# A change to a kernel

A Trainium2 kernel in Tile for eight cores. Each change is traced through the code before it is run; then its result is given, and at the end why.

## The inputs

From the reference program:

~~~python
D_MODEL = 1024
BATCH = 1
SEQ = 1024
DEPTH = 1
ATT_GROUPS = ((128, 1), (512, 4), (2048, 16))
ATT_HEADS_PER_GROUP = 4
ATT_HEADS = ATT_HEADS_PER_GROUP * len(ATT_GROUPS)
ATT_HEAD_DIM = 128
ATT_BLOCK = 128
ATT_W = ATT_HEADS * ATT_HEAD_DIM
ATT_OUT_W = ATT_HEADS_PER_GROUP * ATT_HEAD_DIM
RET_HEADS = 4
RET_QK_DIM = D_MODEL // RET_HEADS
RET_V_DIM = 2 * D_MODEL // RET_HEADS
RET_QK_W = RET_HEADS * RET_QK_DIM
RET_V_W = RET_HEADS * RET_V_DIM
RET_CHUNK = 128
D_FF = 4 * D_MODEL
IN_SPLITS = (ATT_W, ATT_W, ATT_W, RET_QK_W, RET_QK_W, RET_V_W, RET_V_W, D_MODEL, D_MODEL)
IN_W = sum(IN_SPLITS)
EPS = 1e-6
kernel_name = 'hybrid_dilated_attention_retention_block'
_drawn_inputs = setup_float32
def setup_float32(seed: int = 0) -> dict:
    key = jax.random.key(0)
    ks = jax.random.split(key, 14)
    def nrm(k, shape, scale):
        return scale * jax.random.normal(k, shape, jnp.float32)
    return {
        'x': nrm(ks[0], (BATCH, SEQ, D_MODEL), 1.0),
        'norm1_g': 1.0 + nrm(ks[1], (DEPTH, D_MODEL), 0.02),
        'w_in': nrm(ks[2], (DEPTH, D_MODEL, IN_W), D_MODEL ** -0.5),
        'q_norm_g': 1.0 + nrm(ks[3], (DEPTH, ATT_HEADS, ATT_HEAD_DIM), 0.02),
        'k_norm_g': 1.0 + nrm(ks[4], (DEPTH, ATT_HEADS, ATT_HEAD_DIM), 0.02),
        'ret_gn_g': 1.0 + nrm(ks[5], (DEPTH, RET_V_W), 0.02),
        'ret_gn_b': nrm(ks[6], (DEPTH, RET_V_W), 0.02),
        'w_proj_a': nrm(ks[7], (DEPTH, ATT_OUT_W, D_MODEL), ATT_OUT_W ** -0.5),
        'w_proj_b': nrm(ks[8], (DEPTH, RET_V_W, D_MODEL), RET_V_W ** -0.5),
        'w_out': nrm(ks[9], (DEPTH, D_MODEL, D_MODEL), D_MODEL ** -0.5),
        'norm2_g': 1.0 + nrm(ks[10], (DEPTH, D_MODEL), 0.02),
        'w_up': nrm(ks[11], (DEPTH, D_MODEL, D_FF), D_MODEL ** -0.5),
        'w_down': nrm(ks[12], (DEPTH, D_FF, D_MODEL), D_FF ** -0.5),
    }
def setup_float32(seed=0):
    import zlib
    import numpy as np
    out = dict(_drawn_inputs(seed))
    spreads = {}
    factors = {'norm1_g': 3.518,
     'q_norm_g': 8.0,
     'k_norm_g': 8.0,
     'ret_gn_g': 8.0,
     'ret_gn_b': 8.0,
     'norm2_g': 11.417}
    for name, (base, spread) in spreads.items():
        noise = np.random.default_rng([zlib.crc32(name.encode()), seed]).standard_normal(out[name].shape)
        drawn = base * np.exp(spread * noise) if base else spread * noise
        out[name] = jnp.asarray(drawn.astype(out[name].dtype))
    for name, factor in factors.items():
        out[name] = (out[name] * factor).astype(out[name].dtype)
    return out
def setup_inputs():
    return {k: jnp.asarray(v).astype(jnp.bfloat16) for k, v in setup_float32(0).items()}
~~~

## The kernel

This version passes the check below.

~~~python
import numpy as np
import ml_dtypes
import concourse.bass as bass
from concourse import mybir
BF = mybir.dt.bfloat16
F32 = mybir.dt.float32
ALU = mybir.AluOpType
ACT = mybir.ActivationFunctionType
EPS = 1e-6
P = 128
NEG = -1.0e30
MANUAL = {mybir.EngineType.PE}
LNEXP = "natural_log_exp_and_others"
GROUPS = [list(range(8))]
def input_shard_spec():
    return {"x": (None, ("core_a", "core_b", "hbm"), None)}
def _att_bias():
    i = np.arange(128)[:, None].astype(np.float64)
    j = np.arange(128)[None, :].astype(np.float64)
    out = np.zeros((4, 128, 3, 256), np.float32)
    for p in range(4):
        for g, dil in enumerate((1, 4, 16)):
            slope = 2.0 ** (-8.0 * (g * 4 + p + 1) / 12.0)
            for kb in range(2):
                d = i - j + (128 if kb == 0 else 0)
                if g < 2:
                    ok = (d >= 0) & (d <= 128)
                    b = -slope * d * dil
                else:
                    ok = (d >= 0) & (d % 4 == 0)
                    b = -slope * d * 4
                out[p, :, g, kb * 128:(kb + 1) * 128] = np.where(ok, b, NEG)
    return out.reshape(4, 128, 768)
def _ret_table():
    b = np.arange(128)[:, None].astype(np.float64)
    c = np.arange(1024)[None, :].astype(np.float64)
    out = np.zeros((4, 128, 1024), np.float64)
    for p in range(4):
        lg = np.log(1.0 - 2.0 ** (-5.0 - p))
        d = c - b
        out[p] = np.where(d >= 0, np.exp(lg * np.maximum(d, 0.0)), 0.0) / 16.0
    return out.astype(ml_dtypes.bfloat16)
def _consts():
    eye = np.eye(128, dtype=np.float32)
    E = np.zeros((128, 4, 224), np.float32)
    for r in range(4):
        for i in range(r, 128, 4):
            E[i, r, 96 + (i - r) // 4] = 1.0
    H = np.zeros((128, 516), np.float32)
    for l in range(128):
        H[l, 4 * l + 3] = 1.0
    return np.concatenate([eye, E.reshape(128, 896), H], axis=1).astype(ml_dtypes.bfloat16)
def kernel(tc, ins, outs):
    nc = tc.nc
    out = outs[0]
    x = ins["x"][0]
    w_in = ins["w_in"][0].rearrange("(k p) c -> p k c", p=P)
    wproja = ins["w_proj_a"][0].rearrange("(k p) c -> p k c", p=P)
    wprojb = ins["w_proj_b"][0].rearrange("(k p) c -> p k c", p=P)
    wout_d = ins["w_out"][0].rearrange("(k p) c -> p k c", p=P)
    wup_d = ins["w_up"][0].rearrange("(k p) c -> p k c", p=P)
    wdn_d = ins["w_down"][0].rearrange("(k p) c -> p k c", p=P)
    c_bias = nc.inline_tensor(_att_bias(), name="c_bias")
    c_ret = nc.inline_tensor(_ret_table(), name="c_ret")
    c_mat = nc.inline_tensor(_consts(), name="c_mat")
    pid = nc.partition_id()
    odd = pid % 2
    spid = nc.sync.partition_id()
    pair = nc.sync.snap(spid // 2, min_val=0, max_val=3)
    s_odd = nc.sync.snap(spid % 2, min_val=0, max_val=1)
    s_even = nc.sync.snap(1 - s_odd, min_val=0, max_val=1)
    o_pair = nc.sync.snap(pair & (s_odd * 3), min_val=0, max_val=3)
    e_pair = nc.sync.snap(pair & (s_even * 3), min_val=0, max_val=3)
    vec, act, pe, pool, sp = nc.vector, nc.scalar, nc.tensor, nc.gpsimd, nc.sync
    def bank(ps, tag, dtype=F32, name=None):
        n = 512 if dtype == F32 else 1024
        return ps.tile([P, n], dtype, tag=tag, name=name or tag)
    with tc.sbuf_pool(name="base", bufs=1, side="left") as base, \
            tc.sbuf_pool(name="wlate", bufs=1, side="left") as wl:
        ident = base.tile([P, 128], BF, name="ident")
        ones = base.tile([P, 128], BF, name="ones")
        sr = base.tile([P, 16, 512], BF, name="sr")
        send = sr[:, 0:8, :]
        recv = sr[:, 8:16, :]
        gat = sr[:].rearrange("p (r a) f -> p r (a f)", a=2)
        pre = tc.sbuf_pool(name="pre", bufs=1, side="right")
        pre_ = pre.__enter__()
        x_own = pre_.tile([P, 1024], BF, name="x_own")
        xT_own = base.tile([P, 8, 128], BF, name="xT_own")
        xg_own = base.tile([P, 8, 128], BF, name="xg_own")
        prow = base.tile([16, 128], BF, name="prow")
        pcol = base.tile([P, 16], F32, name="pcol")
        g2T = base.tile([P, 8, 128], BF, name="g2T")
        epst = base.tile([P, 1], F32, name="epst")
        sp.dma_start(out=x_own[:], in_=x)
        act.dma_start(out=ident[:], in_=c_mat[:, 0:128])
        for i, nm in enumerate(("norm1_g", "norm2_g")):
            act.dma_start(out=prow[8 * i:8 * i + 8, :], in_=ins[nm][0].rearrange("(k p) -> k p", p=P))
        vec.memset(ones[:], 1.0)
        vec.memset(epst[:], EPS)
        act.preload_act_table_set(LNEXP)
        wout = wl.tile([P, 8, 1024], BF, name="wout")
        XT = wl.tile([P, 16, 512], BF, name="XT")
        W3 = wl.tile([P, 24, 512], BF, name="W3")
        wup0 = wl.tile([P, 8, 512], BF, name="wup0")
        wup = [wup0[:], W3[:, 0:8, :], W3[:, 8:16, :], W3[:, 16:24, :], XT[:, 0:8, :], XT[:, 8:16, :]]
        xg_all = XT[:].rearrange("p (r a) b -> p r (a b)", a=2)
        xT = XT[:].rearrange("p (r a) (k t) -> p r (a k) t", a=2, k=4)
        wsl = W3[:].rearrange("p a b -> p (a b)").rearrange("p (s k c) -> p s k c", s=12, k=8)
        ret_cols = [(4608 + 128 * i, 256) for i in range(2)] + [(5632 + 128 * i, 256) for i in range(2)] \
            + [(8704 + 128 * i, 512) for i in range(4)] + [(6656 + 128 * i, 512) for i in range(4)]
        att_cols = [(1536 * (n % 2) + 512 * (n // 2), 128) for n in range(6)] + [(10752 + 128 * i, 256) for i in range(2)] \
            + [(8704 + 384, 512)] + [(3072 + 512 * g, 128) for g in range(3)]
        qrow = base.tile([6, 128], BF, name="qrow")
        def load_qk_norm():
            for m, nm in ((0, "q_norm_g"), (1, "k_norm_g")):
                sp.dma_start(out=qrow[3 * m:3 * m + 3, :],
                             in_=ins[nm][0].rearrange("(g h) d -> g h d", h=4)[:, bass.ds(pair, 1), :].rearrange("g h d -> (g h) d"))
        def load_slice(i):
            (ra, rs_), (aa, as_) = ret_cols[i], att_cols[i]
            col = (s_even * ra + e_pair * rs_ + s_odd * aa + o_pair * as_).with_bounds(max_val=12672)
            return sp.dma_start(out=wsl[:, i, :, :], in_=w_in[:, :, bass.ds(col, 128)])
        load_qk_norm()
        for i in range(2):
            load_slice(i)
        def load_up(i):
            sp.dma_start(out=wup[i], in_=wup_d[:, :, i * 512:(i + 1) * 512])
        def prefetch():
            sp.dma_start(out=wgb[:], in_=w_in[:, :, 11776:12800])
            sp.dma_start(out=wpa[:], in_=wproja)
            sp.dma_start(out=wpb[:, 0:8, :], in_=wprojb[:, 0:8, :])
            sp.dma_start(out=wpb[:, 8:16, :], in_=wprojb[:, 8:16, :])
            sp.dma_start(out=wout[:], in_=wout_d)
            load_up(0)
        def after(later, earlier):
            tc.add_manual_dep(later.ins, earlier.ins.name,
                              mybir.DependencyInfo(mybir.DependencyClass.Sync, mybir.DependencyReason.DATA), reason="queue order")
        mark = base.tile([P, 1], F32, name="mark")
        so = base.tile([P, 2], F32, name="so")
        ro = base.tile([P, 1], F32, name="ro")
        with tc.psum_pool(name="preps", bufs=1) as pps, \
                tc.manual_schedule(engines=MANUAL):
            xn_own = pre_.tile([P, 1024], BF, name="xn_own")
            tg = bank(pps, "tg", BF)
            pe.transpose(tg[:, 0:16], prow[0:16, :], ident[0:16, 0:16])
            vec.tensor_copy(out=pcol[:], in_=tg[:, 0:16])
            pool.tensor_copy(out=g2T[:], in_=pcol[:, 8:16].unsqueeze(2).to_broadcast([P, 8, 128]))
            j1 = pre_.tile([P, 512], BF, name="j1")
            j2 = pre_.tile([P, 512], BF, name="j2")
            act.activation(out=j1[:], in_=x_own[:, 0:512], func=ACT.Square, accum_out=so[:, 0:1])
            vec.tensor_tensor_reduce(out=j2[:], in0=x_own[:, 512:1024], in1=x_own[:, 512:1024], scale=1.0 / 1024, scalar=EPS,
                                     op0=ALU.mult, op1=ALU.add, accum_out=so[:, 1:2])
            act.activation(out=ro[:], in_=so[:, 0:1], func=ACT.Ln, scale=1.0 / 1024, bias=so[:, 1:2])
            act.activation(out=ro[:], in_=ro[:], func=ACT.Exp, scale=-0.5)
            tr = bank(pps, "tr", BF)
            for k in range(8):
                pe.transpose(tr[:, k * 128:(k + 1) * 128], x_own[:, k * 128:(k + 1) * 128], ident[:])
            for hk in range(2):
                vec.tensor_scalar(out=xn_own[:, 512 * hk:512 * hk + 512], in0=x_own[:, 512 * hk:512 * hk + 512],
                                  scalar1=ro[:], scalar2=None, op0=ALU.mult)
            for hk in range(2):
                tp = bank(pps, f"tp{hk}", BF)
                for k in range(4):
                    kk = 4 * hk + k
                    pe.transpose(tp[:, k * 128:(k + 1) * 128], xn_own[:, kk * 128:(kk + 1) * 128], ident[:])
                vec.tensor_tensor(out=xg_own[:, 4 * hk:4 * hk + 4, :], in0=tp[:, 0:512].rearrange("p (k t) -> p k t", k=4),
                                  in1=pcol[:, 4 * hk:4 * hk + 4].unsqueeze(2).to_broadcast([P, 4, 128]), op=ALU.mult)
            act.copy(out=xT_own[:].rearrange("p k t -> p (k t)"), in_=tr[:])
        pre.__exit__(None, None, None)
        right = tc.sbuf_pool(name="wproj", bufs=1, side="right")
        wp = right.__enter__()
        wpa = wp.tile([P, 4, 1024], BF, name="wpa")
        wpb = wp.tile([P, 16, 1024], BF, name="wpb")
        wgb = wp.tile([P, 8, 1024], BF, name="wgb")
        xg_flat = xg_own[:].rearrange("p k t -> p (k t)")
        with tc.manual_schedule(engines={mybir.EngineType.Pool}), \
                tc.collective(replica_groups=GROUPS, shared_outs=[xg_all], sems=2) as cc:
            incs = [cc.remote_dma_broadcast_einops(xg_all[:, :, 512 * i:512 * i + 512], xg_flat[:, 512 * i:512 * i + 512],
                                                   remote_sem=cc.sems[i], repeat="R p f -> S p R f") for i in range(2)]
            first = pool.memset(mark[:], 0.0)
            for i in range(2):
                cc.wait_inc(cc.sems[i], incs[i], acquire=[xg_all[:, :, 512 * i:512 * i + 512]])
        for i in range(2, 12):
            after(load_slice(i), first)
        lnexp_after, pre_silu = [], []
        def nosync(later, earlier):
            tc.add_manual_dep(later.ins, earlier.ins.name,
                              mybir.DependencyInfo(mybir.DependencyClass.NoSync, mybir.DependencyReason.DATA), reason="table order")
        def rsqrt(dst, src, bias=0.0):
            a = act.activation(out=dst, in_=src, func=ACT.Ln, bias=bias)
            e = act.activation(out=dst, in_=dst, func=ACT.Exp, scale=-0.5)
            pre_silu.append(e)
            for p_ in lnexp_after:
                nosync(a, p_)
        def drive(units, *steps):
            for u in units:
                u()
                for g in steps:
                    next(g, None)
        def drain(g):
            for _ in g:
                pass
        def first_units(units):
            for lo, hi in ((0, 4), (4, 8)):
                for pt, lhs, rhs in units:
                    for k in range(lo, hi):
                        pe.matmul(pt, lhsT=lhs(k), rhs=rhs(k), start=(k == 0), stop=(k == 7))
        def q4(ap):
            return ap.rearrange("p (c t) -> p c t", c=4)
        def gate_b(ps, tags, between=()):
            pts = []
            for hb in range(2):
                pt = bank(ps, tags[hb])
                for c in range(4):
                    for k in range(8):
                        ct = 4 * hb + c
                        pe.matmul(pt[:, c * 128:(c + 1) * 128], lhsT=wgb[:, k, ct * 128:(ct + 1) * 128], rhs=xg_own[:, k, :],
                                  start=(k == 0), stop=(k == 7))
                pts.append(pt)
                for f in between[hb:hb + 1]:
                    f()
            for hb in range(2):
                act.activation(out=sgb[:, 4 * hb:4 * hb + 4, :], in_=q4(pts[hb][:]), func=ACT.Sigmoid)
        sgb = base.tile([P, 8, 128], BF, name="sgb")
        def retention():
            with tc.sbuf_pool(name="ret", bufs=1, side="left") as ar, \
                    tc.sbuf_pool(name="rwork", bufs=2, side="left") as wk_, \
                    tc.psum_pool(name="rps", bufs=1) as ps:
                rt = ar.tile([P, 1024], BF, name="rt")
                gnG = ar.tile([P, 512], BF, name="gnG")
                gnB = ar.tile([P, 512], BF, name="gnB")
                sp.dma_start(out=rt[:], in_=c_ret[bass.ds(pair, 1), :, :].rearrange("a p c -> (a p) c"))
                sp.dma_start(out=gnG[:], in_=ins["ret_gn_g"][0:1, bass.ds(pair * 512, 512)].to_broadcast([P, 512]))
                sp.dma_start(out=gnB[:], in_=ins["ret_gn_b"][0:1, bass.ds(pair * 512, 512)].to_broadcast([P, 512]))
                prefetch()
                qT = ar.tile([P, 2, 1024], BF, name="qT")
                kT = ar.tile([P, 2, 1024], BF, name="kT")
                v = ar.tile([P, 8, 512], BF, name="v")
                sgt = ar.tile([P, 8, 512], BF, name="sgt")
                G2 = ar.tile([P, 8, 512], BF, name="G2")
                sT = [ar.tile([P, (8 - j) * 128], BF, name=f"sT{j}") for j in range(8)]
                class PS:
                    def tile(self, shape, dtype, tag=None, name=None):
                        return ps.tile(shape, dtype, tag=tag, name=name, bufs={"tp": 2, "mm": 3, "o": 3}[tag])
                psx = PS()
                sched = tc.manual_schedule(engines=MANUAL)
                sched.__enter__()
                def run_T(group, split=False):
                    units = []
                    for dst, w, d, h in group:
                        pt = bank(psx, "mm")
                        units.append((pt[:], (lambda k, w=w, d=d: wsl[:, w + d, k, :]), (lambda k, h=h: xT[:, 4 * h:4 * h + 4, k, :])))
                    if split:
                        first_units(units)
                    else:
                        for pt, lhs, rhs in units:
                            for k in range(8):
                                pe.matmul(pt, lhsT=lhs(k), rhs=rhs(k), start=(k == 0), stop=(k == 7))
                    for (pt, _, _), (dst, w, d, h) in zip(units, group):
                        if h == 0:
                            act.copy(out=dst[:, d, h * 512:(h + 1) * 512], in_=pt)
                        else:
                            vec.tensor_copy(out=dst[:, d, h * 512:(h + 1) * 512], in_=pt)
                def proj_v(t):
                    pt = bank(psx, "mm")
                    for k in range(8):
                        pe.matmul(pt[:], lhsT=xT[:, t, k, :], rhs=wsl[:, 8:12, k, :],
                                  start=(k == 0), stop=(k == 7))
                    act.copy(out=v[:, t, :], in_=pt[:])
                silus = []
                def proj_g(t):
                    pt = bank(psx, "mm")
                    n = 384 if t < 4 else 512
                    for k in range(8):
                        pe.matmul(pt[:, 0:n], lhsT=xT[:, t, k, :], rhs=wsl[:, 4:4 + n // 128, k, :],
                                  start=(k == 0), stop=(k == 7))
                    silus.append(act.activation(out=sgt[:, t, 0:n], in_=pt[:, 0:n], func=ACT.Silu))
                    pool.tensor_tensor(out=G2[:, t, 0:n], in0=sgt[:, t, 0:n], in1=gnB[:, 0:n], op=ALU.mult)
                    pool.tensor_tensor(out=sgt[:, t, 0:n], in0=sgt[:, t, 0:n], in1=gnG[:, 0:n], op=ALU.mult)
                    if n < 512:
                        pool.tensor_copy(out=G2[:, t, n:512], in_=gnB[:, n:512])
                        pool.tensor_copy(out=sgt[:, t, n:512], in_=gnG[:, n:512])
                def qk(j):
                    for h in range(j // 4, 2):
                        q0 = max(j, 4 * h) * 128
                        n = (h + 1) * 512 - q0
                        pt = bank(psx, "mm")
                        for d in range(2):
                            pe.matmul(pt[:, 0:n], lhsT=kT[:, d, j * 128:(j + 1) * 128], rhs=qT[:, d, q0:q0 + n],
                                      start=(d == 0), stop=(d == 1))
                        o = q0 - j * 128
                        vec.tensor_tensor(out=sT[j][:, o:o + n], in0=pt[:, 0:n], in1=rt[:, o:o + n], op=ALU.mult)
                def av(i):
                    o = bank(psx, "o")
                    for j in range(i + 1):
                        pe.matmul(o[:], lhsT=sT[j][:, (i - j) * 128:(i - j + 1) * 128], rhs=v[:, j, :],
                                  start=(j == 0), stop=(j == i))
                    st = wk_.tile([P, 6], F32, tag="st", name="st")
                    mv = wk_.tile([P, 2], F32, tag="mv", name="mv")
                    rs = wk_.tile([P, 1], F32, tag="rs", name="rs")
                    nm = wk_.tile([P, 1], F32, tag="nm", name="nm")
                    vec.bn_stats(out=st[:], in_=o[:])
                    vec.bn_aggr(out=mv[:], in_=st[:])
                    rsqrt(rs[:], mv[:, 1:2], epst[:])
                    vec.tensor_scalar(out=nm[:], in0=mv[:, 0:1], scalar1=rs[:], scalar2=-1.0, op0=ALU.mult, op1=ALU.mult)
                    nr = wk_.tile([P, 512], BF, tag="nr", name="nr")
                    act.activation(out=nr[:], in_=o[:], func=ACT.Identity, bias=nm[:], scale=rs[:])
                    t1 = wk_.tile([P, 512], BF, tag="t1", name="t1")
                    vec.tensor_tensor(out=t1[:], in0=nr[:], in1=sgt[:, i, :], op=ALU.mult)
                    t2 = wk_.tile([P, 512], BF, tag="t2", name="t2")
                    vec.tensor_tensor(out=t2[:], in0=t1[:], in1=G2[:, i, :], op=ALU.add)
                    def fin():
                        tp = bank(psx, "tp", BF)
                        for c in range(4):
                            pe.transpose(tp[:, c * 128:(c + 1) * 128], t2[:, c * 128:(c + 1) * 128], ident[:])
                        vec.tensor_copy(out=send[:, i, :], in_=tp[:, 0:512])
                    return fin
                def avs(chunks):
                    f = []
                    for i in chunks:
                        f.append(av(i))
                        yield
                        if len(f) > (1 if i < 5 else 2):
                            f.pop(0)()
                    for n in f[:-1]:
                        yield
                        n()
                    gate_b(psx, ("mm", "mm"), f[-1:])
                tu = [(dst, w, d, h) for dst, w in ((qT, 0), (kT, 2)) for d in range(2) for h in range(2)]
                run_T(tu[:2], split=True)
                for u in tu[2:]:
                    run_T([u])
                load_up(1)
                for t in range(8):
                    proj_g(t)
                    qk(t)
                load_up(2)
                pre = act.preload_act_table_set(LNEXP)
                for si in silus:
                    nosync(pre, si)
                lnexp_after.append(pre)
                g = avs(range(8))
                proj_v(0)
                drive([lambda t=t: proj_v(t) for t in range(1, 8)], g)
                drain(g)
                lnexp_after.clear()
                lnexp_after.clear()
                sched.__exit__(None, None, None)
        def attention():
            with tc.sbuf_pool(name="att", bufs=1, side="left") as ar, \
                    tc.sbuf_pool(name="awork", bufs=2, side="left") as wk_, \
                    tc.psum_pool(name="aps", bufs=1) as ps:
                bias = ar.tile([P, 3, 256], F32, name="bias")
                cm = ar.tile([P, 1412], BF, name="cm")
                sp.dma_start(out=cm[:], in_=c_mat[:, 128:1540])
                sp.dma_start(out=bias[:].rearrange("p g c -> p (g c)"), in_=c_bias[bass.ds(pair, 1), :, :].rearrange("a p c -> (a p) c"))
                prefetch()
                E = cm[:, 0:896].rearrange("p (r c) -> p r c", r=4)
                H = cm[:, 896:1412]
                qT = [ar.tile([P, 1024], BF, name=f"qT{g}") for g in range(3)]
                kT = [ar.tile([P, 1024], BF, name=f"kT{g}") for g in range(3)]
                va = ar.tile([P, 8, 128], BF, name="va")
                vb = ar.tile([P, 8, 256], BF, name="vb")
                xS_t = ar.tile([P, 8, 512], BF, name="xS")
                xS = [a.rearrange("p k (r l) -> p k r l", r=4) for a in (recv, xS_t[:])]
                gqk = ar.tile([P, 6], F32, name="gqk")
                class PS:
                    def tile(self, shape, dtype, tag=None, name=None):
                        return ps.tile(shape, dtype, tag=tag, name=name, bufs={"g": 3, "mm": 3, "o": 1, "den": 1}[tag])
                psx = PS()
                sched = tc.manual_schedule(engines=MANUAL)
                sched.__enter__()
                fins, tags = [], ["mm", "mm", "mm", "o", "den"] * 3
                def proj_qk(units):
                    us = []
                    for h, g, m in units:
                        pt = bank(psx, tags.pop(0))
                        us.append((pt[:], (lambda k, g=g, m=m: wsl[:, 2 * g + m, k, :]), (lambda k, h=h: xT[:, 4 * h:4 * h + 4, k, :])))
                    first_units(us)
                    for (pt, _, _), (h, g, m) in zip(us, units):
                        sq = wk_.tile([P, 512], BF, tag="sq", name="sq", bufs=3)
                        act.activation(out=sq[:], in_=pt, func=ACT.Square)
                        def fin(pt=pt, sq=sq, h=h, g=g, m=m):
                            sp_ = bank(psx, "g")
                            pe.matmul(sp_[:], lhsT=ones[:], rhs=sq[:], start=True, stop=True)
                            rr = wk_.tile([P, 512], F32, tag="f", name="rr", bufs=3)
                            act.activation(out=rr[:], in_=sp_[:], func=ACT.Ln, scale=1.0 / 128, bias=epst[:])
                            act.activation(out=rr[:], in_=rr[:], func=ACT.Exp, scale=-0.5)
                            vec.scalar_tensor_tensor(out=(qT, kT)[m][g][:, h * 512:(h + 1) * 512], in0=pt, scalar=gqk[:, 3 * m + g:3 * m + g + 1],
                                                     in1=rr[:], op0=ALU.mult, op1=ALU.mult)
                        fins.append(fin)
                    while len(fins) > 2:
                        fins.pop(0)()
                def tok_s(ap, h, r):
                    return ap[:, h * 512:(h + 1) * 512].rearrange("p (l r) -> p l r", r=4)[:, :, r]
                def proj_va(t):
                    pt = bank(psx, "mm")
                    for k in range(8):
                        pe.matmul(pt[:, 0:128], lhsT=xT[:, t, k, :], rhs=wsl[:, 9, k, :], start=(k == 0), stop=(k == 7))
                    vec.tensor_copy(out=va[:, t, :], in_=pt[:, 0:128])
                def proj_vb(t):
                    pt = bank(psx, "mm")
                    h, r = t // 4, t % 4
                    for k in range(8):
                        pe.matmul(pt[:, 0:256], lhsT=xS[h][:, k, r, :],
                                  rhs=wsl[:, 10:12, k, :], start=(k == 0), stop=(k == 7))
                    vec.tensor_copy(out=vb[:, t, :], in_=pt[:, 0:256])
                def soft(h):
                    mA = wk_.tile([P, 4], BF, tag="mA", name="mA")
                    mB = wk_.tile([P, 4], BF, tag="mB", name="mB")
                    sA, sB = [], []
                    for u in range(4):
                        c = 4 * h + u
                        nA = 128 if c == 0 else 256
                        k0 = 0 if c == 0 else (c - 1) * 128
                        pt = bank(psx, "g")
                        pe.matmul(pt[:, 0:nA], lhsT=qT[0][:, c * 128:(c + 1) * 128], rhs=kT[0][:, k0:k0 + nA], start=True, stop=True)
                        s = wk_.tile([P, 256], F32, tag=f"sA{u}", name="sA", bufs=1)
                        vec.tensor_tensor_reduce(out=s[:, 0:nA], in0=pt[:, 0:nA], in1=bias[:, 0, 256 - nA:256], scale=1.0, scalar=NEG,
                                                 op0=ALU.add, op1=ALU.max, accum_out=mA[:, u:u + 1])
                        sA.append((s, nA))
                        nB = 128 * (h + 1)
                        pt = bank(psx, "g")
                        for g in (1, 2):
                            if h == 0:
                                keys = tok_s(kT[g], 0, u)
                            else:
                                keys = kT[g][:].rearrange("p (l r) -> p l r", r=4)[:, :, u]
                            pe.matmul(pt[:, (g - 1) * nB:g * nB], lhsT=tok_s(qT[g], h, u), rhs=keys, start=True, stop=True)
                        s = wk_.tile([P, 512], F32, tag=f"sB{u}", name="sB", bufs=1)
                        vec.tensor_tensor_reduce(out=s[:, 0:2 * nB].rearrange("p (g n) -> p g n", g=2),
                                                 in0=pt[:, 0:2 * nB].rearrange("p (g n) -> p g n", g=2),
                                                 in1=bias[:, 1:3, 256 - nB:256], scale=1.0, scalar=NEG,
                                                 op0=ALU.add, op1=ALU.max, accum_out=mB[:, u:u + 1])
                        sB.append((s, nB))
                        yield
                    pm = bank(psx, "g")
                    for r in range(4):
                        for j in range(4):
                            pe.matmul(pm[:, r:r + 1], lhsT=E[:, r, 96 - 32 * j:224 - 32 * j], rhs=mA[:, j:j + 1],
                                      start=(j == 0), stop=(j == 3))
                    for j in range(4):
                        for r in range(4):
                            o = 3 - r + 128 * j
                            pe.matmul(pm[:, 4 + j:5 + j], lhsT=H[:, o:o + 128], rhs=mB[:, r:r + 1],
                                      start=(r == 0), stop=(r == 3))
                    nM = wk_.tile([P, 8], F32, tag="nM", name="nM")
                    vec.tensor_tensor(out=nM[:, 0:4], in0=pm[:, 0:4], in1=mB[:], op=ALU.max)
                    vec.tensor_tensor(out=nM[:, 4:8], in0=pm[:, 4:8], in1=mA[:], op=ALU.max)
                    nN = wk_.tile([P, 8], F32, tag="nN", name="nN")
                    vec.tensor_scalar(out=nN[:], in0=nM[:], scalar1=-1.0, scalar2=None, op0=ALU.mult)
                    yield
                    oT = bank(psx, "o")
                    dn = bank(psx, "den")
                    pts = []
                    for u in range(4):
                        s, nA = sA[u]
                        pA = wk_.tile([P, 256], BF, tag="pA", name="pA")
                        act.activation(out=pA[:, 0:nA], in_=s[:, 0:nA], func=ACT.Exp, bias=nN[:, 4 + u:5 + u])
                        s, nB = sB[u]
                        pB = wk_.tile([P, 512], BF, tag="pB", name="pB")
                        act.activation(out=pB[:, 0:2 * nB], in_=s[:, 0:2 * nB], func=ACT.Exp, bias=nN[:, u:u + 1])
                        tp = bank(psx, "g", BF)
                        n = 0
                        for b in range(nA // 128):
                            pe.transpose(tp[:, n * 128:(n + 1) * 128], pA[:, b * 128:(b + 1) * 128], ident[:])
                            n += 1
                        for b in range(2 * nB // 128):
                            pe.transpose(tp[:, n * 128:(n + 1) * 128], pB[:, b * 128:(b + 1) * 128], ident[:])
                            n += 1
                        pT = wk_.tile([P, 768], BF, tag=f"pT{u}", name="pT", bufs=1)
                        vec.tensor_copy(out=pT[:, 0:n * 128], in_=tp[:, 0:n * 128])
                        pts.append((pT, nA // 128, nB // 128))
                        yield
                    def acc(dst, lhsA, lhsB):
                        for u in range(4):
                            pT, a, _ = pts[u]
                            c = 4 * h + u
                            for b in range(a):
                                pe.matmul(dst[:, u * 128:(u + 1) * 128], lhsT=lhsA(c - (a - 1) + b), rhs=pT[:, b * 128:(b + 1) * 128],
                                          start=(u == 0 and b == 0), stop=False, skip_group_check=True)
                            if u % 2 == 1:
                                yield
                        for u in range(4):
                            pT, a, nb = pts[u]
                            for g in range(2):
                                for b in range(nb):
                                    n = a + g * nb + b
                                    pe.matmul(dst[:].rearrange("p (l r) -> p l r", r=4)[:, :, u],
                                              lhsT=lhsB(4 * b + u, g),
                                              rhs=pT[:, n * 128:(n + 1) * 128], start=False, stop=(g == 1 and b == nb - 1),
                                              skip_group_check=True)
                            if u % 2 == 1:
                                yield
                    yield from acc(dn, lambda kb: ones[:], lambda kt, g: ones[:])
                    rc = wk_.tile([P, 512], F32, tag="f", name="rc", bufs=3)
                    act.activation(out=rc[:], in_=dn[:], func=ACT.Ln)
                    act.activation(out=rc[:], in_=rc[:], func=ACT.Exp, scale=-1.0)
                    yield from acc(oT, lambda kb: va[:, kb, :], lambda kt, g: vb[:, kt, g * 128:(g + 1) * 128])
                    vec.tensor_tensor(out=send[:, 4 * h:4 * h + 4, 0:128], in0=oT[:].rearrange("p (s t) -> p s t", s=4),
                                      in1=rc[:].rearrange("p (s t) -> p s t", s=4), op=ALU.mult)
                def gate(h, j):
                    pt = bank(psx, "mm")
                    for k in range(8):
                        pe.matmul(pt[:], lhsT=wsl[:, 6 + j, k, :], rhs=xT[:, 4 * h:4 * h + 4, k, :], start=(k == 0), stop=(k == 7))
                    z = wk_.tile([P, 512], F32, tag="f", name="z", bufs=3)
                    vec.tensor_scalar(out=z[:], in0=pt[:], scalar1=-80.0, scalar2=None, op0=ALU.max)
                    act.activation(out=z[:], in_=z[:], func=ACT.Exp, scale=-1.0)
                    act.activation(out=z[:], in_=z[:], func=ACT.Ln, bias=1.0)
                    dst = send[:, 4 * h:4 * h + 4, 128 + 128 * j:256 + 128 * j]
                    sg = wk_.tile([P, 512], BF, tag="sq", name="sg", bufs=3)
                    act.activation(out=sg[:], in_=z[:], func=ACT.Exp, scale=-1.0)
                    if j < 2:
                        vec.tensor_copy(out=dst, in_=sg[:].rearrange("p (s t) -> p s t", s=4))
                    else:
                        vec.tensor_tensor(out=dst, in0=pt[:].rearrange("p (s t) -> p s t", s=4),
                                          in1=sg[:].rearrange("p (s t) -> p s t", s=4), op=ALU.mult)
                def gq_prep():
                    tp = bank(psx, "g", BF)
                    pe.transpose(tp[:, 0:6], qrow[0:6, :], ident[0:6, 0:6])
                    vec.tensor_scalar(out=gqk[:, 0:3], in0=tp[:, 0:3], scalar1=128.0 ** -0.5, scalar2=None, op0=ALU.mult)
                    vec.tensor_copy(out=gqk[:, 3:6], in_=tp[:, 3:6])
                pool.memset(send[:, 4:8, 384:512], 1.0)
                for h in range(2):
                    for k in range(8):
                        pool.tensor_copy(out=xS[h][:, k, :, :].rearrange("p r (R l) -> p R l r", R=4),
                                         in_=xT[:, 4 * h:4 * h + 4, k, :].rearrange("p R (l r) -> p R l r", r=4))
                qu = [(h, n // 2, n % 2) for n in range(6) for h in range(2)]
                proj_qk(qu[:2])
                gq_prep()
                for u in qu[2:]:
                    proj_qk([u])
                load_up(1)
                g0, g1 = soft(0), soft(1)
                fins.pop(0)()
                proj_vb(0)
                fins.pop(0)()
                proj_vb(1)
                drive([lambda t=t: proj_vb(t) for t in range(2, 4)] +
                      [lambda t=t: (proj_va(2 * t), proj_va(2 * t + 1)) for t in range(2)], g0)
                gate(0, 0)
                next(g0)
                drive([lambda h=h, j=j: gate(h, j) for h, j in ((1, 0), (0, 1), (1, 1))], g0)
                load_up(2)
                next(g0)
                for _ in range(4):
                    next(g0)
                    next(g0)
                    next(g1)
                gate(0, 2)
                drain(g0)
                next(g1)
                drive([lambda t=t: (proj_vb(t), proj_va(t)) for t in range(4, 8)], g1)
                drain(g1)
                gate_b(psx, ("g", "g"))
                sched.__exit__(None, None, None)
        ss = base.tile([P, 8], F32, name="ss")
        for role in tc.Switch(odd, 2):
            (retention, attention)[role]()
        with tc.sbuf_pool(name="post", bufs=1, side="left") as po, tc.psum_pool(name="tps", bufs=8) as tps:
            wup += [po.tile([P, 8, 512], BF, name=f"wup{i}")[:] for i in range(6, 8)]
            wd = [po.tile([P, 32, 512], BF, name="wd0")]
            with tc.manual_schedule(engines={mybir.EngineType.Pool}), \
                    tc.collective(replica_groups=GROUPS, shared_outs=[recv], sems=1) as cc:
                (rsem,) = cc.sems
                inc = cc.remote_dma_broadcast_einops(recv, send, remote_sem=rsem, rearrange="R p S f -> S p R f")
                cc.wait_inc(rsem, inc, acquire=[recv])
                late = [pool.dma_start(out=wup[i], in_=wup_d[:, :, i * 512:(i + 1) * 512]) for i in range(3, 7)]
            w7 = sp.dma_start(out=wup[7], in_=wup_d[:, :, 7 * 512:8 * 512])
            after(w7, late[0])
            for i in range(2):
                after(sp.dma_start(out=wd[0][:, 16 * i:16 * i + 16, :], in_=wdn_d[:, 16 * i:16 * i + 16, 0:512]), late[0])
            rpair = recv.rearrange("p (h o) f -> p h o f", o=2)
            gr = po.tile([P, 4, 128], BF, name="gr")
            vec.tensor_tensor(out=gr[:], in0=rpair[:, :, 0, 384:512], in1=rpair[:, :, 1, 384:512], op=ALU.mult)
            yT = po.tile([P, 8, 128], BF, name="yT")
            for hb in range(2):
                pA, pB = bank(tps, "t"), bank(tps, "t")
                for c in range(4):
                    ct = 4 * hb + c
                    for k in range(4):
                        pe.matmul(pA[:, c * 128:(c + 1) * 128], lhsT=wpa[:, k, ct * 128:(ct + 1) * 128], rhs=recv[:, 2 * k + 1, 0:128],
                                  start=(k == 0), stop=(k == 3))
                t1 = po.tile([P, 4, 128], F32, tag="y1", name="y1")
                for i in range(2):
                    vec.tensor_tensor(out=t1[:, 2 * i:2 * i + 2, :], in0=q4(pA[:])[:, 2 * i:2 * i + 2, :],
                                      in1=recv[:, 2 * (2 * hb + i) + 1, 128:384].rearrange("p (a b) -> p a b", a=2), op=ALU.mult)
                for c in range(4):
                    ct = 4 * hb + c
                    for k in range(16):
                        pe.matmul(pB[:, c * 128:(c + 1) * 128], lhsT=wpb[:, k, ct * 128:(ct + 1) * 128],
                                  rhs=recv[:, 2 * (k // 4), (k % 4) * 128:(k % 4 + 1) * 128] if k % 4 < 3 else gr[:, k // 4, :],
                                  start=(k == 0), stop=(k == 15))
                t2 = po.tile([P, 4, 128], F32, tag="y2", name="y2")
                vec.tensor_tensor(out=t2[:], in0=q4(pB[:]), in1=sgb[:, 4 * hb:4 * hb + 4, :], op=ALU.mult)
                vec.tensor_tensor(out=yT[:, 4 * hb:4 * hb + 4, :], in0=t1[:], in1=t2[:], op=ALU.add)
            right.__exit__(None, None, None)
            with tc.sbuf_pool(name="late", bufs=1, side="right") as la:
                wd.append(la.tile([P, 32, 512], BF, name="wd1"))
                for i in range(2):
                    sp.dma_start(out=wd[1][:, 16 * i:16 * i + 16, :], in_=wdn_d[:, 16 * i:16 * i + 16, 512:1024])
                hT = la.tile([P, 32, 128], BF, name="hT")
                x2T = la.tile([P, 8, 128], BF, name="x2T")
                xg2 = la.tile([P, 8, 128], BF, name="xg2")
                xps = [bank(tps, "t"), bank(tps, "t")]
                for kh in range(2):
                    for hb in range(2):
                        for c in range(4):
                            ct = 4 * hb + c
                            for k in range(4 * kh, 4 * kh + 4):
                                pe.matmul(xps[hb][:, c * 128:(c + 1) * 128], lhsT=wout[:, k, ct * 128:(ct + 1) * 128], rhs=yT[:, k, :],
                                          start=(k == 0 and c == 0), stop=(k == 7), skip_group_check=True)
                for hb in range(2):
                    s = slice(4 * hb, 4 * hb + 4)
                    vec.tensor_tensor(out=x2T[:, s, :], in0=q4(xps[hb][:]), in1=xT_own[:, s, :], op=ALU.add)
                    vec.tensor_tensor(out=xg2[:, s, :], in0=x2T[:, s, :], in1=g2T[:, s, :], op=ALU.mult)
                o_sb = la.tile([P, 1024], BF, name="o_sb")
                x2 = la.tile([P, 1024], BF, name="x2")
                sq = la.tile([P, 8, 128], BF, name="sq2")
                rr = la.tile([P, 1], F32, name="rr2")
                mm = la.tile([P, 1], F32, name="mm2")
                act.activation(out=sq[:], in_=x2T[:], func=ACT.Square)
                for ub in range(8):
                    pt = bank(tps, "t")
                    for c in range(4):
                        f = 4 * ub + c
                        for k in range(8):
                            pe.matmul(pt[:, c * 128:(c + 1) * 128], lhsT=wup[f // 4][:, k, (f % 4) * 128:(f % 4 + 1) * 128], rhs=xg2[:, k, :],
                                      start=(k == 0), stop=(k == 7))
                    rl = la.tile([P, 512], F32, tag="rl", name="rl", bufs=2)
                    act.activation(out=rl[:], in_=pt[:], func=ACT.Relu)
                    vec.tensor_tensor(out=hT[:, 4 * ub:4 * ub + 4, :], in0=q4(pt[:]), in1=q4(rl[:]), op=ALU.mult)
                    if ub == 1:
                        p2 = bank(tps, "t")
                        for k in range(8):
                            pe.matmul(p2[:, 0:1], lhsT=sq[:, k, :], rhs=ones[:, 0:1], start=(k == 0), stop=(k == 7))
                        vec.tensor_scalar(out=mm[:], in0=p2[:, 0:1], scalar1=1.0 / 1024, scalar2=EPS, op0=ALU.mult, op1=ALU.add)
                        vec.reciprocal(out=rr[:], in_=mm[:])
                        p3 = bank(tps, "t", BF)
                        for k in range(8):
                            pe.transpose(p3[:, k * 128:(k + 1) * 128], x2T[:, k, :], ident[:])
                        act.copy(out=x2[:], in_=p3[:])
                with tc.collective(replica_groups=GROUPS, shared_outs=[gat], sems=4) as cc:
                    for n, (a, b) in enumerate(((0, 256), (256, 512), (512, 768), (768, 1024))):
                        pt = bank(tps, "t")
                        w = wd[a // 512]
                        for f in range(32):
                            pe.matmul(pt[:, 0:b - a], lhsT=hT[:, f, :], rhs=w[:, f, a % 512:a % 512 + b - a], start=(f == 0), stop=(f == 31))
                        vec.scalar_tensor_tensor(out=o_sb[:, a:b], in0=pt[:, 0:b - a], scalar=rr[:], in1=x2[:, a:b], op0=ALU.mult, op1=ALU.add)
                        inc = cc.remote_dma_broadcast_einops(gat[:, :, a:b], o_sb[:, a:b], remote_sem=cc.sems[n], repeat="R p f -> S p R f")
                        cc.wait_inc(cc.sems[n], inc, acquire=[gat[:, :, a:b]])
                        sp.dma_start(out=out[0].rearrange("(r p) f -> p r f", p=P)[:, :, a:b], in_=gat[:, :, a:b])
~~~

## The check

Each version is built for the chip and then run in the instruction-level simulator with its race detector on. The run must end, and the outputs must be finite and agree with the reference within bounds. A version can fail by a data race, a semaphore race, a deadlock, NaN or inf, wrong values, a read of memory that it has not written, or a refusal by the build. The simulator fills memory that was never written with NaN and refuses most reads of bytes that still belong to an earlier tile. Tile gives a tile its slot at its first write; tiles of one tag take their slots in the order in which the code first writes them, while other ready work may be reordered; a deadlock over slots is found when the kernel is built. The race detector takes semaphore waits and drains, with what follows from them, as order. Queue order serves between TensorE's matmuls and transposes, except in the row-tile case below; on another engine it does not order a compute instruction's write after an earlier compute instruction's read, whatever the distance. It also counts as data races, when nothing orders them, two engines on one PSUM bank and 32-partition quadrant, reads included; two matmuls from different row tiles of one tiling mode into one bank and quadrant; and two Pool instructions in which different Q7 cores both read or both write the same 16 partitions, the cores being counted from each operand's start partition. A wait on an engine's compute instruction covers its earlier compute instructions. Most reads of SBUF or PSUM bytes last written under another tensor's name are refused, padding included.

## Change 1, to the kernel above

~~~diff
--- before.py
+++ after.py
@@ -120,9 +120,9 @@
             (ra, rs_), (aa, as_) = ret_cols[i], att_cols[i]
             col = (s_even * ra + e_pair * rs_ + s_odd * aa + o_pair * as_).with_bounds(max_val=12672)
             return sp.dma_start(out=wsl[:, i, :, :], in_=w_in[:, :, bass.ds(col, 128)])
-        load_qk_norm()
         for i in range(2):
             load_slice(i)
+        load_qk_norm()
         def load_up(i):
             sp.dma_start(out=wup[i], in_=wup_d[:, :, i * 512:(i + 1) * 512])
         def prefetch():
@@ -163,8 +163,14 @@
                 for k in range(4):
                     kk = 4 * hk + k
                     pe.transpose(tp[:, k * 128:(k + 1) * 128], xn_own[:, kk * 128:(kk + 1) * 128], ident[:])
-                vec.tensor_tensor(out=xg_own[:, 4 * hk:4 * hk + 4, :], in0=tp[:, 0:512].rearrange("p (k t) -> p k t", k=4),
-                                  in1=pcol[:, 4 * hk:4 * hk + 4].unsqueeze(2).to_broadcast([P, 4, 128]), op=ALU.mult)
+                kk = 4 * hk
+                vec.tensor_tensor(out=xg_own[:, kk:kk + 2, :], in0=tp[:, 0:256].rearrange("p (k t) -> p k t", k=2),
+                                  in1=pcol[:, kk:kk + 2].unsqueeze(2).to_broadcast([P, 2, 128]), op=ALU.mult)
+                for k in (2, 3):
+                    act.activation(out=xg_own[:, kk + k, :], in_=tp[:, k * 128:(k + 1) * 128], func=ACT.Copy, scale=pcol[:, kk + k:kk + k + 1])
+            wm = bank(pps, "tw")
+            for k in range(9):
+                pe.matmul(wm[:], lhsT=xg_own[:, 0, :], rhs=xg_own[:, 0:4, :], start=True, stop=True)
             act.copy(out=xT_own[:].rearrange("p k t -> p (k t)"), in_=tr[:])
         pre.__exit__(None, None, None)
         right = tc.sbuf_pool(name="wproj", bufs=1, side="right")
@@ -270,16 +276,15 @@
                 silus = []
                 def proj_g(t):
                     pt = bank(psx, "mm")
-                    n = 384 if t < 4 else 512
+                    n = 384
                     for k in range(8):
                         pe.matmul(pt[:, 0:n], lhsT=xT[:, t, k, :], rhs=wsl[:, 4:4 + n // 128, k, :],
                                   start=(k == 0), stop=(k == 7))
                     silus.append(act.activation(out=sgt[:, t, 0:n], in_=pt[:, 0:n], func=ACT.Silu))
                     pool.tensor_tensor(out=G2[:, t, 0:n], in0=sgt[:, t, 0:n], in1=gnB[:, 0:n], op=ALU.mult)
                     pool.tensor_tensor(out=sgt[:, t, 0:n], in0=sgt[:, t, 0:n], in1=gnG[:, 0:n], op=ALU.mult)
-                    if n < 512:
-                        pool.tensor_copy(out=G2[:, t, n:512], in_=gnB[:, n:512])
-                        pool.tensor_copy(out=sgt[:, t, n:512], in_=gnG[:, n:512])
+                    pool.tensor_copy(out=G2[:, t, n:512], in_=gnB[:, n:512])
+                    pool.tensor_copy(out=sgt[:, t, n:512], in_=gnG[:, n:512])
                 def qk(j):
                     for h in range(j // 4, 2):
                         q0 = max(j, 4 * h) * 128
@@ -327,8 +332,8 @@
                         n()
                     gate_b(psx, ("mm", "mm"), f[-1:])
                 tu = [(dst, w, d, h) for dst, w in ((qT, 0), (kT, 2)) for d in range(2) for h in range(2)]
-                run_T(tu[:2], split=True)
-                for u in tu[2:]:
+                run_T(tu[:3], split=True)
+                for u in tu[3:]:
                     run_T([u])
                 load_up(1)
                 for t in range(8):
@@ -341,7 +346,9 @@
                 lnexp_after.append(pre)
                 g = avs(range(8))
                 proj_v(0)
-                drive([lambda t=t: proj_v(t) for t in range(1, 8)], g)
+                drive([lambda t=t: proj_v(t) for t in range(1, 4)], g)
+                load_up(4)
+                drive([lambda t=t: proj_v(t) for t in range(4, 8)], g)
                 drain(g)
                 lnexp_after.clear()
                 lnexp_after.clear()
@@ -398,8 +405,8 @@
                     for k in range(8):
                         pe.matmul(pt[:, 0:128], lhsT=xT[:, t, k, :], rhs=wsl[:, 9, k, :], start=(k == 0), stop=(k == 7))
                     vec.tensor_copy(out=va[:, t, :], in_=pt[:, 0:128])
-                def proj_vb(t):
-                    pt = bank(psx, "mm")
+                def proj_vb(t, tag="mm"):
+                    pt = bank(psx, tag)
                     h, r = t // 4, t % 4
                     for k in range(8):
                         pe.matmul(pt[:, 0:256], lhsT=xS[h][:, k, r, :],
@@ -520,37 +527,62 @@
                     pe.transpose(tp[:, 0:6], qrow[0:6, :], ident[0:6, 0:6])
                     vec.tensor_scalar(out=gqk[:, 0:3], in0=tp[:, 0:3], scalar1=128.0 ** -0.5, scalar2=None, op0=ALU.mult)
                     vec.tensor_copy(out=gqk[:, 3:6], in_=tp[:, 3:6])
-                pool.memset(send[:, 4:8, 384:512], 1.0)
                 for h in range(2):
                     for k in range(8):
                         pool.tensor_copy(out=xS[h][:, k, :, :].rearrange("p r (R l) -> p R l r", R=4),
                                          in_=xT[:, 4 * h:4 * h + 4, k, :].rearrange("p R (l r) -> p R l r", r=4))
                 qu = [(h, n // 2, n % 2) for n in range(6) for h in range(2)]
-                proj_qk(qu[:2])
+                proj_qk(qu[:3])
                 gq_prep()
-                for u in qu[2:]:
+                for u in qu[3:]:
                     proj_qk([u])
                 load_up(1)
                 g0, g1 = soft(0), soft(1)
                 fins.pop(0)()
                 proj_vb(0)
                 fins.pop(0)()
-                proj_vb(1)
-                drive([lambda t=t: proj_vb(t) for t in range(2, 4)] +
-                      [lambda t=t: (proj_va(2 * t), proj_va(2 * t + 1)) for t in range(2)], g0)
+                proj_vb(1, "o")
+                proj_vb(2, "g")
+                next(g0)
                 gate(0, 0)
                 next(g0)
-                drive([lambda h=h, j=j: gate(h, j) for h, j in ((1, 0), (0, 1), (1, 1))], g0)
+                gate(1, 0)
+                next(g0)
+                proj_vb(3)
+                next(g0)
+                gate(0, 1)
+                next(g0)
+                proj_va(0)
+                proj_va(1)
+                next(g0)
+                gate(1, 1)
                 load_up(2)
                 next(g0)
-                for _ in range(4):
+                proj_va(2)
+                proj_va(3)
+                next(g0)
+                gate(0, 2)
+                load_up(4)
+                next(g0)
+                proj_vb(4)
+                for t in range(4):
                     next(g0)
                     next(g0)
+                    if t == 1:
+                        proj_vb(5)
                     next(g1)
-                gate(0, 2)
                 drain(g0)
+                gate(1, 2)
                 next(g1)
-                drive([lambda t=t: (proj_vb(t), proj_va(t)) for t in range(4, 8)], g1)
+                proj_vb(6)
+                next(g1)
+                proj_vb(7)
+                next(g1)
+                proj_va(4)
+                proj_va(5)
+                next(g1)
+                proj_va(6)
+                proj_va(7)
                 drain(g1)
                 gate_b(psx, ("g", "g"))
                 sched.__exit__(None, None, None)
@@ -565,7 +597,7 @@
                 (rsem,) = cc.sems
                 inc = cc.remote_dma_broadcast_einops(recv, send, remote_sem=rsem, rearrange="R p S f -> S p R f")
                 cc.wait_inc(rsem, inc, acquire=[recv])
-                late = [pool.dma_start(out=wup[i], in_=wup_d[:, :, i * 512:(i + 1) * 512]) for i in range(3, 7)]
+                late = [pool.dma_start(out=wup[i], in_=wup_d[:, :, i * 512:(i + 1) * 512]) for i in (3, 5, 6)]
             w7 = sp.dma_start(out=wup[7], in_=wup_d[:, :, 7 * 512:8 * 512])
             after(w7, late[0])
             for i in range(2):
@@ -620,9 +652,16 @@
                 rr = la.tile([P, 1], F32, name="rr2")
                 mm = la.tile([P, 1], F32, name="mm2")
                 act.activation(out=sq[:], in_=x2T[:], func=ACT.Square)
+                ups = [bank(tps, "t"), bank(tps, "t")]
+                for kh in range(2):
+                    for ub in range(2):
+                        for c in range(4):
+                            for k in range(4 * kh, 4 * kh + 4):
+                                pe.matmul(ups[ub][:, c * 128:(c + 1) * 128], lhsT=wup[ub][:, k, c * 128:(c + 1) * 128], rhs=xg2[:, k, :],
+                                          start=(k == 0 and c == 0), stop=(k == 7), skip_group_check=True)
                 for ub in range(8):
-                    pt = bank(tps, "t")
-                    for c in range(4):
+                    pt = ups[ub] if ub < 2 else bank(tps, "t")
+                    for c in range(4 if ub >= 2 else 0):
                         f = 4 * ub + c
                         for k in range(8):
                             pe.matmul(pt[:, c * 128:(c + 1) * 128], lhsT=wup[f // 4][:, k, (f % 4) * 128:(f % 4 + 1) * 128], rhs=xg2[:, k, :],
~~~

### Trace

1. The diff in order, without judgement.
 - `load_qk_norm()` moves behind the two first `load_slice` calls; it writes `qrow`.
 - The prelude splits the `xg_own` evacuation between VectorE and ScalarE, and adds nine matmuls into a new PSUM tag `tw`.
 - `proj_g` fixes `n = 384` for every `t`; `sgt` and `G2` columns 384:512 always come from `gnG` and `gnB`.
 - `run_T` takes three units in its split call; tag `mm`.
 - `load_up(4)` goes into both roles; it writes `XT[:, 0:8, :]`.
 - `proj_vb` gets a `tag` argument.
 - The memset of `send[:, 4:8, 384:512]` goes away and `gate(1, 2)` appears.
 - `proj_qk(qu[:3])` replaces `proj_qk(qu[:2])` ahead of `gq_prep()`.
 - The attention interleave of `g0` and `g1` is rewritten.
 - `late` becomes blocks 3, 5, 6.
 - The first two up-projection blocks are split into K halves in `ups`.

2. `qrow`: the DMA is still issued before the Switch, and `gq_prep` is its only reader. Moving it changes only queue position on SP. Closed.

3. Prelude. Does the split leave any of `xg_own` unwritten, or collide in PSUM? For `hk=0`, VectorE writes `kk` 0,1 from `tp[:, 0:256]` and ScalarE writes 2,3 from columns 256:512; for `hk=1` the numbers are 4,5 and 6,7. All eight are covered. VectorE and ScalarE both read one bank, and the Trainium skill's PSUM page counts two engines reading one bank and quadrant as a collision. Tile serializes two engines on one bank of a tensor, so the reads are ordered. `scale=pcol[...]` is a per-partition [128,1] F32 operand, legal for ScalarE. `wm` has 512 F32 columns, one bank, and reads `xg_own` 0:4 after it is written. The banks in `preps` are tg, tr, tp0, tp1, tw: five of eight. Nothing found.

4. `proj_g` and the gates. With `n = 384`, `wsl[:, 4:7]` is read for all `t`; columns 384:512 of an even core's output become normalised value times `gnG` plus `gnB`. On the odd core `gate(h, 2)` uses slice 8, column 8704+384+512·pair, and writes `send[:, 4h:4h+4, 384:512]`. `gr` multiplies the even and odd parts. Before the change the odd part was 1.0 for tokens 512 to 1023; now `gate(1, 2)` writes it as SiLU. Both `gate(0, 2)` and `gate(1, 2)` are called, so every byte is written. Values agree.

5. `load_up(4)`. Does it destroy `xT` that is still wanted? `xT[:, t]` lives in `XT` rows 2t and 2t+1, so rows 0:8 hold t = 0..3. Retention calls it after `proj_v(0..3)`; only `proj_v(4..7)` follow, and `gate_b` reads `xg_own`. Attention calls it after `gate(0, 2)` and `proj_va(0..3)`; later readers are `gate(1, 2)`, `proj_va(4..7)` and `proj_vb`, which reads `xS`. The tracked write-after-read orders the DMA behind the earlier matmuls. Both roles load block 4, so dropping it from `late` leaves no gap. `load_up(2)` covers slices 4 to 7, and `gate(0..1, 0..1)` are all issued before it.

6. `run_T(tu[:3])` opens three `mm` banks, and `mm` has three buffers; the copies free them afterwards. Closed.

7. `proj_qk(qu[:3])`. `qu` begins (0,0,0), (1,0,0), (0,0,1). The pops take tags mm, mm, mm, which fits three buffers. Per unit a Square is issued and `fins.append(fin)` runs, so after the loop `len(fins)` is 3. The function then ends with
 `while len(fins) > 2: fins.pop(0)()`.
 Before the change two units gave length 2 and no pop. Now one pop runs inside the first call. Which lines does that `fin` issue? For h=0, g=0, m=0: the ones matmul, Ln, Exp, then `vec.scalar_tensor_tensor(... scalar=gqk[:, 3 * m + g:3 * m + g + 1] ...)`, that is `gqk[:, 0:1]`.

8. Who writes `gqk` before that? `gqk = ar.tile([P, 6], F32, name="gqk")` only names it. The sole writers are the two VectorE lines in `gq_prep`: `out=gqk[:, 0:3]` and `out=gqk[:, 3:6]`. `gq_prep()` is called on the line after `proj_qk(qu[:3])`. In program order the read therefore comes first. Could the scheduler swap them? A read followed by a write of the same bytes is tracked as write-after-read, so the write has to stay behind the read. The tile has had no first write, hence no slot holding its data. Every attention core traces this code on every schedule. This is followed through to a failure: `qT[0][:, 0:512]` would be scaled by bytes that were never written.

9. Remaining attention order. `soft` yields 4 + 1 + 4 + 4 + 4 = 17 times. The explicit `next(g0)` calls are nine before the loop and eight within it: 17, then `drain`. `g1` advances four times there, after `g0` has issued its exponentials at yields 6 to 9, so the one-buffer `sA{u}` and `sB{u}` tiles are free in order. `proj_vb(0..3)` and `proj_va(0..3)` precede `g0`'s `oT` accumulation. All of `vb` and `va` is written before `g1` reaches its `oT` accumulation inside `drain(g1)`. `proj_vb(1, "o")` and `proj_vb(2, "g")` are evacuated by VectorE before those banks are needed. Nothing more here.

10. `ups`: `start=(k == 0 and c == 0)` sends one `first_mm` per bank. By the Trainium skill's PSUM page it clears the bits over the whole bank, so c = 1..3 overwrite at k = 0 and the second K half adds. That sums correctly.

11. Weighing. The gate split, the early load of block 4 and the K-half accumulation all hold. The one fault is certain on every schedule: the first `fin` reads `gqk` ahead of its only writers. The likely first report is a read of memory never written; NaN surfacing through the arithmetic, or a refusal at build time, is the lesser alternative form of the same fault.

Verdict before the run: it reads memory that it has not written, or goes out of bounds (chance of passing: 3 in 100).

### Result

The version read memory that it had not written, or went out of bounds.

~~~text
concourse.bass_interp.WorkerFailure: Worker process crashed during simulation: 2 (exit code 1), 4 (exit code 1), 8 (exit code 1)
Worker 2 raised RuntimeError: Attempt to read data for sbuf tensor gqk_900 (id: 114) accessed memory that's uninitialized
(The other workers' errors are in this exception's `raised`, and on stderr.)
~~~

## Trying a fix

Steps 7 and 8 found this fault: the uninitialized `gqk_900` is the `gqk` tile that the `fin` popped inside `proj_qk(qu[:3])` reads. A repair must trace `gq_prep()` ahead of that call, which keeps the three-unit opening and the bound of two pending `fins`.

~~~diff
--- before.py
+++ after.py
@@ -533,6 +533,6 @@
                                          in_=xT[:, 4 * h:4 * h + 4, k, :].rearrange("p R (l r) -> p R l r", r=4))
                 qu = [(h, n // 2, n % 2) for n in range(6) for h in range(2)]
+                gq_prep()
                 proj_qk(qu[:3])
-                gq_prep()
                 for u in qu[3:]:
                     proj_qk([u])
~~~

Both VectorE writes of `gqk` now precede every `fin`, so Tile makes the reads wait for them. `gq_prep` needs only `qrow` and `ident`, both loaded before the Switch, and one of three `g` banks. Tags stay in step: the fourth `mm` unit is the sixth overall, after the first `fin`. The remaining risk is a fault further on in the rewritten interleave, which the early crash could have hidden; the counts of yields and banks show none. Chance of passing: 88 in 100.

The patched version passed the check.

The pass confirms that tracing `gq_prep()` ahead of the first batch cures the fault and that the rest of the change stands in this check; the patched version was not run on a chip. The three-unit batch stays. What it gives up is that the transpose of `qrow` now stands in TensorE's queue ahead of the first projections, so they wait behind its DMA. The move was not the only possible repair: raising the limit for the first call alone would also put the writes of `gqk` ahead of the first `fin`, but that was not run.

## Why change 1 failed

The deciding rule is that a tile must be written before it is read; it comes from the check's text. A later write of the same bytes stays behind the read, so no schedule could have saved it. Before the change `proj_qk(qu[:2])` left two closures, the loop popped nothing, and `gq_prep()` ran first. A chip would be harmed as well (not run): `qT[0][:, 0:512]` would be scaled by leftover bytes.

The trace in hindsight. Steps 7 and 8 decided it, and they hold.

The recounts that hold as well: nine plus eight `next(g0)` calls against 17 yields, five banks in `preps`, slices 4 to 7 under `load_up(2)`, and `XT` rows 0:8 holding t = 0..3.

The result settles the alternatives left open in step 11: the build accepted the kernel, and the simulator refused the read itself rather than reporting a NaN. The patched version keeps the other edits and passed, so nothing that the check detects remained in the prelude split, `load_up(4)`, `gate(1, 2)` or `ups`.

To carry over. When a change enlarges the first batch fed to a deferred queue with a length limit, count whether the queue now pops inside that call, and check that everything the popped closure reads is written before that pop.
